# A change to a kernel

A Trainium2 kernel in raw Bass. Each change is traced through the code before it is run; then its result is given, and at the end why.

## The inputs

From the reference program:

~~~python
D_MODEL = 1024
BATCH = 1
SEQ = 512
DEPTH = 1
DEC_BATCH = 8
DEC_SEQ = 16
PAST_LEN = 512
CHUNK = 64
D_CONV = 1024
CONV_W = 3
N_RET_HEADS = 4
RET_DK = 256
RET_DV = 512
D_RET_QK = N_RET_HEADS * RET_DK
D_RET_V = N_RET_HEADS * RET_DV
D_FF = 2816
ROPE_BASE = 10000.0
LN_EPS = 1e-5
GN_EPS = 1e-6
ALPHA = (2 * DEPTH) ** 0.25
BETA = (8 * DEPTH) ** -0.25
SPLITS = (D_CONV, D_CONV, D_CONV, D_RET_QK, D_RET_QK, D_RET_V, D_RET_V, D_MODEL, D_MODEL)
D_IN = sum(SPLITS)
kernel_name = "hybrid_shortconv_retention_macaron_deepnorm_step"
_drawn_inputs = setup_inputs
def setup_inputs(seed: int = 0) -> dict:
    key = jax.random.key(seed)
    ks = jax.random.split(key, 24)
    f32 = jnp.float32
    def nrm(k, shape, scale):
        return jax.random.normal(k, shape, f32) * scale
    def gain(k):
        return 1.0 + nrm(k, (DEPTH, D_MODEL), 0.02)
    def bias(k):
        return nrm(k, (DEPTH, D_MODEL), 0.02)
    col_scale = jnp.concatenate([
        jnp.full((n,), BETA if i in (2, 5) else 1.0, f32) for i, n in enumerate(SPLITS)])
    return {
        "x_prompt": nrm(ks[0], (BATCH, SEQ, D_MODEL), 1.0),
        "x_sample": nrm(ks[1], (DEC_BATCH, DEC_SEQ, D_MODEL), 1.0),
        "cache_conv": nrm(ks[2], (DEPTH, DEC_BATCH, CONV_W - 1, D_CONV), 1.0),
        "state_ret": nrm(ks[3], (DEPTH, DEC_BATCH, N_RET_HEADS, RET_DK, RET_DV), 1.0),
        "ln1_g": gain(ks[4]),
        "ln1_b": bias(ks[5]),
        "ffn1_w_up": nrm(ks[6], (DEPTH, D_MODEL, 2 * D_FF), D_MODEL ** -0.5),
        "ffn1_w_down": nrm(ks[7], (DEPTH, D_FF, D_MODEL), BETA * D_FF ** -0.5),
        "w_in": nrm(ks[8], (DEPTH, D_MODEL, D_IN), D_MODEL ** -0.5) * col_scale,
        "conv_w": nrm(ks[9], (DEPTH, CONV_W, D_CONV), CONV_W ** -0.5),
        "w_conv_br": nrm(ks[10], (DEPTH, D_CONV, D_MODEL), BETA * D_CONV ** -0.5),
        "w_ret_br": nrm(ks[11], (DEPTH, D_RET_V, D_MODEL), BETA * D_RET_V ** -0.5),
        "w_out": nrm(ks[12], (DEPTH, D_MODEL, D_MODEL), BETA * D_MODEL ** -0.5),
        "ln2_g": gain(ks[13]),
        "ln2_b": bias(ks[14]),
        "ffn2_w_up": nrm(ks[15], (DEPTH, D_MODEL, 2 * D_FF), D_MODEL ** -0.5),
        "ffn2_w_down": nrm(ks[16], (DEPTH, D_FF, D_MODEL), BETA * D_FF ** -0.5),
        "ln3_g": gain(ks[17]),
        "ln3_b": bias(ks[18]),
    }
def setup_inputs(seed=0):
    import zlib
    import numpy as np
    out = dict(_drawn_inputs(seed))
    spreads = {}
    factors = {'ln2_g': 2.717, 'ln2_b': 2.836, 'ln3_g': 2.875, 'ln3_b': 2.903}
    for name, (base, spread) in spreads.items():
        noise = np.random.default_rng([zlib.crc32(name.encode()), seed]).standard_normal(out[name].shape)
        drawn = base * np.exp(spread * noise) if base else spread * noise
        out[name] = __import__('jax').numpy.asarray(drawn.astype(out[name].dtype))
    for name, factor in factors.items():
        out[name] = (out[name] * factor).astype(out[name].dtype)
    return out
~~~

## The kernel

This version passes the check below. Parts that the changes do not touch are left out, as marked.

~~~python
from contextlib import ExitStack
import concourse.bass as bass
import numpy as np
from concourse import mybir
D = 1024
NP, NS_, TS = 512, 8, 16
NT = NP + NS_ * TS
TT = NT // 128
PT = NP // 128
HALF = NT // 2
KT = D // 128
D_FF = 2816
FT = D_FF // 128
PAIRS = 10
GROUPS = (2, 4, 4, 4, 4, 4)
H, DK, DV = 4, 256, 512
PAST_LEN = 512
ALPHA = 2.0 ** 0.25
LN_EPS, GN_EPS = 1e-5, 1e-6
ROPE_BASE = 10000.0
EARLY = 3
LEAD = 1
X_PIECES = [(half, range(k, k + 2)) for half in range(2) for k in range(0, KT, 2)]
NSPL = 3
FFN_CHUNKS = 4 + FT
QUADS = 2 * PAIRS
NQRAW = 2
HEAD_CHUNKS = 16
# ... lines 29 to 32 left out
    def __init__(self, at=0):
        self.at = at
# ... lines 35 to 38 left out
    def add(self, k=1):
        self.at += k
A11, S12, A12, S3, A22, S4 = range(6)
# ... lines 42 to 78 left out
def build_layer(nc, a):
# ... lines 80 to 82 left out
    with ctx:
        def sb(name, shape, dt=f32):
            return ctx.enter_context(nc.sbuf_tensor(name, shape, dt))
        def sem(name):
            return ctx.enter_context(nc.semaphore(name))
        z = sb("z", [128, TT, D])
        xh_at = (nc.sbuf_base + 31) // 32 * 32
        xh = sb("xh", [128, KT, NT], f32r)
        xl_at = (nc.sbuf_base + 31) // 32 * 32
        xl = sb("xl", [128, KT, NT], f32r)
# ... lines 93 to 95 left out
        wl = nc.alloc_sbuf_tensor_at("wl", [128, NSPL, D], f32r, offset=raw_at)
        wh = sb("wh", [128, NSPL, D], f32r)
        ident = sb("ident", [128, 128])
        mv = sb("mv", [128, TT + 1, 2])
# ... lines 100 to 120 left out
        sig, h32 = fz.take("sig", [128, NT]), fz.take("h32", [128, NT])
# ... lines 122 to 129 left out
        hh = fm.take("hh", [128, max(GROUPS), NT], f32r)
        hl = fm.take("hl", [128, max(GROUPS), NT], f32r)
        xin = Region(h_at).take("xin", [128, KT, NT])
# ... lines 133 to 169 left out
        cm.at = sums_at
        mh, ml = cm.take("mh", [128, KT, NT], f32r), cm.take("ml", [128, KT, NT], f32r)
# ... lines 172 to 176 left out
        ps = ctx.enter_context(nc.psum_tensor("ps", [128, 8, 512], f32))
        raw_loaded = [sem(f"raw_loaded{i}") for i in range(NSPL)]
        hi_loaded = [sem(f"hi_loaded{i}") for i in range(NSPL)]
        chunk_split = sem("chunk_split")
        quad_loaded = [sem(f"quad_loaded{i}") for i in range(2 * NQRAW)]
        pool_sums, dve_sums = sem("pool_sums"), sem("dve_sums")
        quad_hi, quad_ready = sem("quad_hi"), sem("quad_ready")
        chain_full, chain_copied = sem("chain_full"), sem("chain_copied")
        y_full = sem("y_full")
        c22_made, quad_summed = sem("c22_made"), sem("quad_summed")
        sig_made, h_summed, h_hi = sem("sig_made"), sem("h_summed"), sem("h_hi")
        t_summed, t_hi, t_ready = sem("t_summed"), sem("t_hi"), sem("t_ready")
        chunk_used = sem("chunk_used")
        psum_full, psum_free = sem("psum_full"), sem("psum_free")
        x_in = [sem(f"x_in{n}") for n in range(len(X_PIECES))]
        consts_in, z_in, ln_in, table_in, rope_in, cache_in = (
            sem(n) for n in ("consts_in", "z_in", "ln_in", "table_in", "rope_in", "cache_in"))
        dve_step = sem("dve_step")
# ... lines 195 to 200 stand in the diff
        packed = sem("packed")
        keys_masked = sem("keys_masked")
        conv_ready = sem("conv_ready")
        state_in = [sem(f"state_in{i}") for i in range(4)]
        state_out = [sem(f"state_out{i}") for i in range(4)]
        z_saved, y_out, conv_out, sp_out = sem("z_saved"), sem("y_out"), sem("conv_out"), sem("sp_out")
        block = ctx.enter_context(nc.Block())
        def cols(k, w, of):
            return of[:, k * w:(k + 1) * w]
# ... lines 210 to 219 left out
        def four(v):
            return v.rearrange("p (a b) -> p a b", a=4)
# ... lines 222 to 227 left out
        def gated_parts(n):
            dp, pt = (n // 2, n % 2) if n < 4 else (n - 4, None)
            dvs = slice(2 * dp, 2 * dp + 2)
            if n < 4:
                def part(t):
# ... lines 233 to 243 left out
        def _(sync):
            ck, qk = Count(), Count()
            def load(n):
                for _ in range(n):
                    c = ck.at
                    if c >= NSPL:
                        sync.wait_ge(chunk_used, c - NSPL + 1)
                    sync.dma_start(raw[:, c % NSPL, :], a["weights"][c]).then_inc(raw_loaded[c % NSPL], 16)
                    ck.add()
            def load_quad(k):
                n, end = qk.at, QUADS * (k + 1)
                if n == end:
                    return
                for part, what in ((0, S3), (1, A22)):
                    slot = 2 * (n % NQRAW) + part
                    if n >= NQRAW:
                        sync.wait_ge(quad_ready, operand(n - NQRAW, what))
# ... lines 261 to 267 stand in the diff
                load_quad(k)
                load(3)
                for g in range(1, len(GROUPS)):
                    load(2)
                    load_quad(k)
                    load(1)
                    for _ in range(3):
                        load_quad(k)
                    load(1)
# ... lines 277 to 281 left out
        def _(pool):
            ck, hk, qk = Count(), Count(), Count()
            def high(n):
                while hk.at < min(n, CHUNKS):
                    c = hk.at
                    if c >= NSPL:
                        pool.wait_ge(chunk_used, c - NSPL + 1)
                    pool.dma_start(wh[:, c % NSPL, :], a["weights"][c]).then_inc(hi_loaded[c % NSPL], 16)
                    hk.add()
            def low():
                c = ck.at
                high(c + 1)
                r = c % NSPL
                pool.wait_ge(raw_loaded[r], 16 * (c // NSPL + 1))
                pool.wait_ge(hi_loaded[r], 16 * (c // NSPL + 1))
                pool.tensor_tensor(wl[:, r, :], raw[:, r, :], wh[:, r, :].bitcast(f32),
                                   ALU.subtract).then_inc(chunk_split, 1)
                ck.add()
            def sums(k):
# ... lines 301 to 306 left out
                if n:
                    pool.wait_ge(quad_ready, operand(n - 1, S12))
                pool.tensor_tensor(qs[:, 0, :], qraw[:, c0, 512:1024], qraw[:, c1, 512:1024],
                                   ALU.add).then_inc(pool_sums, 1)
                if n:
                    pool.wait_ge(quad_ready, operand(n - 1, S3))
                pool.tensor_tensor(qs[:, 2, :], qraw[:, c0, 0:512], qraw[:, c0, 512:1024],
# ... lines 314 to 322 stand in the diff
                sums(k)
                low()
                for g in range(1, len(GROUPS)):
                    high(ck(3))
                    for _ in range(3):
                        sums(k)
                        low()
                    sums(k)
                    low()
            ffn(0)
            for _ in range(H * HEAD_CHUNKS + 7 * KT):
                high(ck(2))
                low()
            ffn(1)
        @block.tensor
        def _(pe):
            ck, bk, hr, zr, hd, kc = (Count() for _ in range(6))
            owed = [False]
            def mm(out, lhs, rhs, start, stop, adds=False):
                ins = nc.tensor.matmul(out, lhs, rhs, start=start, stop=stop, skip_group_check=adds)
                if owed[0]:
                    owed[0] = False
                    ins.then_inc(chunk_used, 1)
                return ins
            def mm3(out, lhs, rhs, start, stop, adds=False):
                mm(out, lhs[1], rhs[0], start, False, adds)
                mm(out, lhs[0], rhs[1], False, False, adds)
                return mm(out, lhs[0], rhs[0], False, stop, adds)
# ... lines 351 to 356 left out
            def chunk():
                s = ck.at % NSPL
                ck.add()
                pe.wait_ge(chunk_split, ck())
                return s
            def unit(w_of, x_hi, x_lo, kts, x_wait=None, skipped=0):
                b = bank(2)
                for half in range(2):
                    c = slice(half * HALF, (half + 1) * HALF)
                    for k in range(kts):
                        if x_wait:
                            x_wait(half, k)
                        last = mm3(ps[:, b + half, 0:HALF], w_of(k), (x_hi[:, k, c], x_lo[:, k, c]),
                                   k == 0, k == kts - 1)
                    last.then_inc(psum_full, 1 + (skipped if half else 0))
            def by_halves(own, w_ofs, x, kts, before_half, chunk_each=False):
                for half in range(2):
                    before_half(half)
                    c = slice(half * HALF, (half + 1) * HALF)
                    for u, w_of in enumerate(w_ofs):
                        for k in range(kts):
                            last = mm3(ps[:, (own + 2 * u) % 8 + half, 0:HALF], w_of(k),
                                       (x[0][:, k, c], x[1][:, k, c]), k == 0, k == kts - 1)
                        if half == 1:
                            last.then_inc(psum_full, 2)
                            owed[0] = chunk_each
            def unit_of_chunk(x_hi=xh, x_lo=xl, x_wait=None):
                s = chunk()
                unit(lambda k: (cols(k, 128, wh[:, s, :]), cols(k, 128, wl[:, s, :])), x_hi, x_lo, KT, x_wait)
                owed[0] = True
            def natural(n_chunks, l_hi, l_lo, before=None, ends_stage=False, led=None):
                b0 = bk.at - LEAD if led is not None else bk.at
                def product(s, k, t):
                    if k == 0:
                        bank()
                    tok, kk = slice(t * 128, (t + 1) * 128), k % 2
                    last = mm3(ps[:, (b0 + t) % 8, :], (l_hi[:, k, tok], l_lo[:, k, tok]),
                               (cols(kk, 512, wh[:, s, :]), cols(kk, 512, wl[:, s, :])),
# ... lines 395 to 421 stand in the diff
                for t in range(LEAD):
                    b, tok = bank(), slice(t * 128, (t + 1) * 128)
                    for kk in range(2):
                        mm3(ps[:, b, :], (hh[:, kk, tok], hl[:, kk, tok]),
                            (cols(kk, 512, wh[:, s, :]), cols(kk, 512, wl[:, s, :])), kk == 0, False)
                return s
            def product(bank_at, slot, x, start):
                for k in range(4):
                    last = mm3(ps[:, bank_at, 0:HALF], (cols(k, 128, wqh[:, slot, :]), cols(k, 128, wql[:, slot, :])),
                               (x[0][:, k, :], x[1][:, k, :]), start and k == 0, k == 3, adds=not start)
                return last
# ... lines 433 to 438 left out
            def first_product(n):
                pe.wait_ge(quad_ready, operand(n, A11))
                roles[n] = bank_roles(bank(3))
                product(roles[n][0], SLOT[A11], b11, True).then_inc(chain_full, 1)
            def quad(n):
                led = None
# ... lines 445 to 447 left out
                if n % QUADS == 0:
                    pe.wait_ge(t_ready, 4 * (n // QUADS) + 4)
                pe.wait_ge(quad_ready, operand(n, S12))
                product(w, SLOT[S12], n1, True)
                pe.wait_ge(chain_copied, chained(n, P1))
                product(x, SLOT[S12] + 1, n2, False).then_inc(chain_full, 1)
                pe.wait_ge(quad_ready, operand(n, A12))
                product(y, SLOT[A12], b21, True).then_inc(y_full, 1)
                pe.wait_ge(chain_copied, chained(n, P6))
                pe.wait_ge(quad_ready, operand(n, S3))
                product(x, SLOT[S3], t3, False).then_inc(chain_full, 1)
                if n % 4 != 3:
                    first_product(n + 1)
                else:
                    led = lead_down()
                pe.wait_ge(chain_copied, chained(n, P7))
                pe.wait_ge(quad_ready, operand(n, A22))
                product(x, SLOT[A22], t4, False).then_inc(chain_full, 1)
                pe.wait_ge(c22_made, n + 1)
                pe.wait_ge(quad_ready, operand(n, S4))
                product(w, SLOT[S4], b22, False).then_inc(psum_full, 3)
                return led
            def x_piece(half, k):
                for n, (h, ks) in enumerate(X_PIECES):
                    if (half, k) == (h, ks[0]):
                        pe.wait_ge(x_ready, n + 1)
            def ffn(first):
# ... lines 475 to 478 left out
                n = 0 if first else QUADS
                for g, tiles in enumerate(GROUPS):
                    led = None
                    if g:
                        for q in range(4):
# ... lines 484 to 492 stand in the diff
                    zr.add()
                    pe.wait_ge(z_ready, zr())
                    for q in range(2):
                        b = bank()
                        for k in range(4):
                            last = nc.tensor.transpose(cols(k, 128, ps[:, b, :]),
                                                       cols(4 * q + k, 128, z[:, t, :]), ident[:, :])
                            if owed[0]:
                                owed[0] = False
                                last.then_inc(chunk_used, 1)
                        last.then_inc(psum_full, 1)
                pe.wait_ge(psum_free, bk())
# ... lines 505 to 517 left out
            def transposed(srcs, done=True):
                b = bank()
                for k, src in enumerate(srcs):
                    last = nc.tensor.transpose(cols(k, 128, ps[:, b, :]), src, ident[:, :])
                    if owed[0]:
                        owed[0] = False
                        last.then_inc(chunk_used, 1)
                last.then_inc(psum_full, 1)
# ... lines 526 to 528 left out
            def state_products(group, slots):
                for bb in slots:
                    kc.add()
                    pe.wait_ge(keys_masked, kc())
                    for d in range(2):
                        b = bank()
                        last = mm(ps[:, b, :], km[:, bb, d * 128:(d + 1) * 128],
                                  vp[:, (4 * group + bb) // 2, :], True, True)
                    last.then_inc(psum_full, 2)
            def cross(group, i):
# ... lines 539 to 546 left out
                for bb in range(4):
                    s = SC0[4] + 16 * (4 * group + bb)
                    last = mm(ps[32 * bb:32 * bb + 32, b, :], sc[:, s:s + 32], vs[:, :], False, True)
                last.then_inc(psum_full, 1)
            def head(i):
# ... lines 552 to 561 left out
                for j in range(TT):
# ... lines 563 to 566 left out
                    for d in range(2):
                        last = mm3(ps[:, b, at:at + n], (kh[:, d, kt], kl[:, d, kt]),
                                   (qh[:, d, q0:q0 + n], ql[:, d, q0:q0 + n]), d == 0, d == 1)
                    if j != 3:
                        last.then_inc(psum_full, 1)
# ... lines 572 to 576 left out
                for t in range(PT):
                    b = bank()
                    for j in range(t + 1):
                        c = SC0[j] + (t - j) * 128
                        last = mm3(ps[:, b, :], (sch[:, c:c + 128], scl[:, c:c + 128]),
                                   (vh[:, j, :], vl[:, j, :]), j == 0, j == t)
                    last.then_inc(psum_full, 1)
# ... lines 584 to 596 left out
                for d in range(2):
                    b = bank()
                    c = slice(d * 128, (d + 1) * 128)
                    for j in range(PT):
                        last = mm3(ps[:, b, :], (knh[:, j, c], knl[:, j, c]), (vh[:, j, :], vl[:, j, :]),
                                   j == 0, j == PT - 1)
                    last.then_inc(psum_full, 1)
                assert bk.at - u0 == U_OUT
                for m in range(4):
# ... lines 606 to 608 left out
                    if m == 0:
                        bank(4)
                        by_halves(bk.at - 4, w_ofs, (ogh, ogl), 4, lambda half: head_wait())
# ... lines 612 to 622 left out
            for i in range(H):
                head(i)
            for _ in range(3 * KT):
                unit_of_chunk()
            for _ in range(KT):
                unit_of_chunk()
                unit_of_chunk()
# ... lines 630 to 636 stand in the diff
        @block.scalar
        def _(act):
            bk, root, ad, sn, hi = (Count() for _ in range(5))
            roles, merged = {}, {}
            def result(ins):
                ad.add()
                ins.then_inc(act_done, 1)
            def copy(out, in_, **kw):
                return nc.scalar.activation(out, in_, ACT.Copy, **kw)
            def full(n=1):
                b = bk.at % 8
                bk.add(n)
                act.wait_ge(psum_full, bk())
# ... lines 650 to 653 left out
            def quad_hi_part(n, what):
                act.wait_ge(quad_loaded[2 * (n % NQRAW) + (what != A11)], 16 * (n // NQRAW + 1))
                if what == S12:
                    act.wait_ge(dve_sums, 2 * n + 1)
                if what == S3:
                    act.wait_ge(pool_sums, 2 * n + 2)
                if what == S4:
                    act.wait_ge(dve_sums, 2 * n + 2)
                hi.add()
                assert hi.at == operand(n, what)
                copy(quad_slot(wqh, what), quad_source(n, what)).then_inc(quad_hi, 1)
            def chain_copy(n, product, out, **kw):
                act.wait_ge(chain_full, chained(n, product))
# ... lines 667 to 684 stand in the diff
                if n % 2 == 0:
                    act.wait_ge(psum_free, merged[n])
                    act.wait_ge(h_ready, 2 * (n // QUADS + 1) + 2 * (n // 2))
                    nc.scalar.activation(quad_tile(1), c, ACT.Sigmoid).then_inc(sig_made, 1)
                else:
                    at = 2 * (n // 2 % 2)
                    act.wait_ge(h_summed, n // 2 + 1)
                    copy(by_tile(hh[:, at:at + 2, :]), c).then_inc(h_hi, 1)
# ... lines 693 to 724 left out
            def ffn(k):
                window(k)
                for g in range(1, len(GROUPS)):
                    for q in range(4):
                        quad(QUADS * k + 4 * (g - 1) + q)
                    bk.add(2 * TT)
            def roots(c0, c1):
# ... lines 732 to 750 stand in the diff
            act.dma_start(odd_even[:, :], a["odd_even"]).then_inc(consts_in, 16)
            act.dma_start(convw[:, :, :], a["conv_w"]).then_inc(cache_in, 16)
# ... lines 753 to 759 stand in the diff
            act.dma_start(sin[:, :], a["sin"]).then_inc(rope_in, 16)
            act.wait_ge(consts_in, 32)
            def dram_state(t, group, slot, i):
                return a[t][4 * group + slot, bass.ds(i, 1)].rearrange("o (k p) e -> p (o k) e", p=128)
            def state_load(i, group):
# ... lines 765 to 772 left out
            def masked_keys(group):
                for bb in range(4):
                    st = 4 * group + bb
                    copy(km[:, bb, :], kp[:, st // 2, :].bitcast(f32),
                         scale=odd_even[:, st % 2:st % 2 + 1]).then_inc(keys_masked, 1)
# ... lines 778 to 783 left out
            def head(i):
# ... lines 785 to 821 left out
                for half in range(2):
                    act.wait_ge(psum_full, bk(1 + half))
# ... lines 824 to 827 left out
                for n in range(6):
                    act.wait_ge(psum_free, bk(1))
                    hi, _, tmp, _ = gated_parts(n)
# ... lines 831 to 835 left out
                act.wait_ge(psum_full, bk(U_S1B + 4 - U_SP))
# ... lines 837 to 855 left out
            def merge(i):
                for j in range(4):
# ... lines 858 to 861 left out
                    result(nc.scalar.activation(two(cy[:, j % 2, :]), pair(b), ACT.Sigmoid))
                    bk.add(2)
            for i in range(2):
                merge(i)
            act.wait_ge(z_saved, 16)
            act.wait_ge(psum_free, bk())
# ... lines 868 to 874 stand in the diff
            roots(0, EARLY)
            roots(EARLY, TT)
            for t in range(TT):
                act.wait_ge(z_ready, 2 * TT + t + 1)
                dst = a["y_prompt"][t * 128:(t + 1) * 128, :] if t < PT else a["y_sample"]
                act.dma_start(dst, z[:, t, :]).then_inc(y_out, 16)
            act.wait_ge(y_out, 16 * TT)
            act.wait_ge(conv_out, 16)
            act.wait_ge(sp_out, 16 * H)
            for slot in range(4):
                act.wait_ge(state_out[slot], 32 * H)
        @block.vector
        def _(dve):
            bk, ad, st, hr, zr, root, lo = (Count() for _ in range(7))
            V = nc.vector
            def step(ins):
                st.add()
                ins.then_inc(dve_step, 1)
            def after():
                dve.wait_ge(dve_step, st())
            def full(n=1):
                b = bk.at % 8
                bk.add(n)
                dve.wait_ge(psum_full, bk())
                return b
            def act_result(n=1):
                ad.add(n)
                dve.wait_ge(act_done, ad())
            def tt(out, x, y, op):
                return V.tensor_tensor(out, x, y, op)
            def split(hi, lo, x):
                step(V.tensor_copy(hi, x))
                after()
                return tt(lo, x, hi.bitcast(f32), ALU.subtract)
            def quad_lo_part(n, what):
# ... lines 910 to 912 left out
                tt(quad_slot(wql, what), quad_source(n, what), quad_slot(wqh, what).bitcast(f32),
                   ALU.subtract).then_inc(quad_ready, 1)
            def second_sum(n):
                dve.wait_ge(pool_sums, 2 * n + 1)
                if n:
                    dve.wait_ge(quad_ready, operand(n - 1, S12))
                tt(qs[:, 1, :], qs[:, 0, :], quad_source(n, A11), ALU.add).then_inc(dve_sums, 1)
            def fourth_sum(n):
                dve.wait_ge(dve_sums, 2 * n + 1)
                if n:
                    dve.wait_ge(quad_ready, operand(n - 1, S4))
                tt(qs[:, 3, :], qs[:, 1, :], quad_source(n, A12), ALU.add).then_inc(dve_sums, 1)
            def x_sums(ffn):
# ... lines 926 to 929 left out
                tt(n1, b11, b12, ALU.subtract).then_inc(t_summed, 1)
                tt(t3, b22, b12, ALU.subtract).then_inc(t_summed, 1)
                dve.wait_ge(t_summed, t0 + 1)
                V.scalar_tensor_tensor(out=n2, in0=n1, scalar=-1.0, in1=b22, op0=ALU.mult,
                                       op1=ALU.subtract).then_inc(t_summed, 1)
                dve.wait_ge(t_summed, t0 + 3)
                V.scalar_tensor_tensor(out=t4, in0=n2, scalar=-1.0, in1=b21, op0=ALU.mult,
                                       op1=ALU.subtract).then_inc(t_summed, 1)
            def x_lo_parts(ffn):
                dve.wait_ge(t_summed, 4 * ffn + 4)
                for j, t in enumerate((0, 2, 1, 3)):
                    dve.wait_ge(t_hi, 4 * ffn + j + 1)
                    tt(tl[:, t, :], t32[:, t, :], th[:, t, :].bitcast(f32), ALU.subtract).then_inc(t_ready, 1)
            def plain_tile(u):
                act_result()
                b = full(2)
                s = two(sig[:, :])
                tt(s, pair(b), s, ALU.mult).then_inc(psum_free, 2)
                dve.wait_ge(psum_free, bk())
# ... lines 949 to 955 stand in the diff
                dve.wait_ge(h_hi, n // 2 + 1)
                tt(by_tile(hl[:, at:at + 2, :]), quad_tile(1), by_tile(h.bitcast(f32)),
                   ALU.subtract).then_inc(h_ready, 2)
            def quad(n):
                q, c = n % QUADS, quad_tile(n % 2)
                prepares, starts, ends = q + 1 < QUADS, q % 4 == 0, q % 4 == 3
                _, y, w = bank_roles(bk.at % 8)
# ... lines 963 to 976 left out
                tt(c[:, 3, :], pu[:, n % 2, 2, :], ps[:, w, 0:HALF], ALU.subtract).then_inc(c22_made, 1)
# ... lines 978 to 986 left out
                tt(c[:, 0:2, :], pu[:, n % 2, 0:2, :], ps[:, y:y + 2, 0:HALF], ALU.add).then_inc(psum_free, 3)
# ... lines 988 to 997 left out
            def ffn(k):
# ... lines 999 to 1004 left out
                quad_lo_part(n, A11)
                quad_lo_part(n, S12)
                plain_tile(1)
                for what in (A12, S3, A22, S4):
                    quad_lo_part(n, what)
# ... lines 1010 to 1023 stand in the diff
                    b = full()
                    zt = cols(half, 512, z[:, t, :])
                    V.scalar_tensor_tensor(out=zt, in0=ps[:, b, :], scalar=scale, in1=zt,
                                           op0=ALU.mult, op1=ALU.add).then_inc(psum_free, 1)
                dve.wait_ge(psum_free, bk())
            def inv_root(c0, c1, eps):
                var, r, inv, t = mv[:, c0:c1, 1], rt[:, 1, c0:c1], rt[:, 2, c0:c1], rt[:, 3, c0:c1]
                root.add()
                V.tensor_scalar(rt[:, 0, c0:c1], var, eps, None, ALU.add).then_inc(root_asked, 1)
# ... lines 1033 to 1043 left out
            def moments(half, tiles):
                for t in tiles:
                    step(V.bn_stats(stats[:, t, 6 * half:6 * half + 6], cols(half, 512, z[:, t, :])))
            def inv_deviation(tiles):
                after()
                for t in tiles:
                    step(V.bn_aggr(mv[:, t, :], stats[:, t, :]))
                after()
                inv_root(tiles[0], tiles[-1] + 1, LN_EPS / ALPHA ** 2)
            def scale_and_shift(tiles):
                for t in tiles:
                    step(V.scalar_tensor_tensor(out=z[:, t, :], in0=z[:, t, :], scalar=mv[:, t, 0:1],
                                                in1=lng[:, :], op0=ALU.subtract, op1=ALU.mult))
# ... lines 1057 to 1075 stand in the diff
                if transpose:
                    to_T(late)
            def to_T(tiles):
                for t in tiles:
                    for q in range(2):
                        b = full()
                        act_result()
                        part = slice(4 * q, 4 * q + 4), slice(t * 128, (t + 1) * 128)
                        tt(xl[:, part[0], part[1]], ps[:, b, :].rearrange("p (a b) -> p a b", a=4),
# ... lines 1085 to 1093 stand in the diff
            step(V.memset(yr, 0.0))
            step(V.memset(qx[:, :, 128:144], 0.0))
            step(V.memset(sc[:, 1408:1424], 0.0))
            step(V.memset(vp[96:128, :, :].bitcast(f32), 0.0))
            step(V.memset(kp[96:128, :, :].bitcast(f32), 0.0))
            dve.wait_ge(rope_in, 32)
# ... lines 1100 to 1113 left out
            def normalise(b, c, out):
                V.tensor_scalar(out, ps[:, b, :], mv[:, c, 0:1], rt[:, 2, c:c + 1],
                                ALU.subtract, ALU.mult).then_inc(psum_free, 1)
            def signal_head():
                after()
                V.memset(rt[:, 3, 5:6], 0.0).then_inc(head_ready, 1)
            def gated(n):
                b = full()
                _, _, tmp, silu = gated_parts(n)
# ... lines 1123 to 1129 left out
            def gated_lo(n):
                act_result()
                hi, lo, tmp, _ = gated_parts(n)
                step(tt(lo, tmp, hi.bitcast(f32), ALU.subtract))
            def head(i):
                u0 = bk.at
                dve.wait_ge(psum_full, bk(2))
# ... lines 1137 to 1141 left out
                for t in range(TT):
# ... lines 1143 to 1145 left out
                    tt(lo, ps[:, b, :], hi.bitcast(f32), ALU.subtract).then_inc(psum_free, 1)
                for t in range(TT):
# ... lines 1148 to 1150 left out
                    split(hi, lo, kd[:, t % 2, :]).then_inc(psum_free, 1)
# ... lines 1152 to 1237 left out
            for slot in range(4):
                dve.wait_ge(state_out[slot], 32 * H)
            dve.wait_ge(sp_out, 16 * H)
            dve.wait_ge(cache_in, 32)
            step(V.memset(upr[:, :, 0:2], 0.0))
            def conv(i):
                for jj in range(4):
# ... lines 1245 to 1276 left out
                    split(one(zh[:, f, :]), one(zl[:, f, :]), cz[:, 0, :]).then_inc(conv_ready, 1)
            for i in range(2):
                conv(i)
            def merge(i):
                for jj in range(4):
# ... lines 1282 to 1284 left out
                    dve.wait_ge(conv_ready, i * 4 + (KT + jj))
# ... lines 1286 to 1288 left out
                    step(tt(two(csb[:, s, :]), pair(b), two(csb[:, s, :]), ALU.mult))
                    after()
                    tt(cz[:, 0, :], cz[:, 0, :], csb[:, s, :], ALU.add).then_inc(psum_free, 2)
                    dve.wait_ge(psum_free, bk())
                    split(one(mh[:, f, :]), one(ml[:, f, :]), cz[:, 0, :]).then_inc(conv_ready, 1)
            for i in range(2):
# ... lines 1295 to 1304 stand in the diff
    f = np.float32
    lg = np.log(f(1.0) - f(2.0) ** (f(-5.0) - np.arange(H, dtype=f))).astype(f)
    k = np.arange(128)
    t = np.zeros((H, 128, HT_W), f)
    scale = f(DK ** -0.5)
    for h in range(H):
        diff = np.arange(NP)[None, :] - k[:, None]
        t[h, :, HT_S:HT_S + NP] = np.where(diff >= 0, np.exp(lg[h] * np.maximum(diff, 0).astype(f)), 0) * scale
# ... lines 1313 to 1321 left out
def rope_tables():
    f = np.float32
    half = DK // 2
# ... lines 1325 to 1337 left out
def weight_chunks(ffn1_up, ffn1_down, w_in, w_conv, w_ret, w_out, ffn2_up, ffn2_down):
# ... lines 1339 to 1341 left out
    def t_unit(w, c):
        out.append(tiled(w[:, c:c + 128], 128))
    def natural(w, c, k0, k1):
        for k in range(k0, k1, 2):
            out.append(tiled(w[k * 128:(k + 2) * 128, c:c + 512], 512))
    def ffn(up, down):
        f0 = 0
        for tiles in GROUPS:
# ... lines 1350 to 1357 stand in the diff
    for h in range(H):
        for first in (q + h * DK, k + h * DK):
            t_unit(w_in, first)
            t_unit(w_in, first + 128)
        natural(w_in, v + h * DV, 0, KT)
# ... lines 1363 to 1373 left out
    for half in range(2):
# ... lines 1375 to 1419 left out
~~~

## The check

Each version is built for the chip and then run in the instruction-level simulator with its race detector on. The run must end, and the outputs must be finite and agree with the reference within bounds. A version can fail by a data race, a semaphore race, a deadlock, NaN or inf, wrong values, a read of memory that it has not written, or a refusal by the build. The simulator fills memory that was never written with NaN and refuses most reads of bytes that still belong to an earlier tile.

## Change 1, to the kernel above

~~~diff
--- before.py
+++ after.py
@@ -195,6 +195,8 @@
         act_done = sem("act_done")
         x_ready = sem("x_ready")
         h_ready = sem("h_ready")
+        plain_summed = sem("plain_summed")
+        x_kept = sem("x_kept")
         z_ready = sem("z_ready")
         root_asked = sem("root_asked")
         head_ready = sem("head_ready")
@@ -261,7 +263,15 @@
                     sync.dma_start(qraw[:, slot, :], a["quads"][2 * n + part]).then_inc(quad_loaded[slot], 16)
                 qk.add()
             def ffn(k):
-                load(3)
+                load(1)
+                if k == 0:
+                    for n in range(len(X_PIECES) // 2):
+                        sync.wait_ge(x_in[n], 16)
+                load(1)
+                if k == 0:
+                    for n in range(len(X_PIECES) // 2, len(X_PIECES)):
+                        sync.wait_ge(x_in[n], 16)
+                load(1)
                 if k == 1:
                     sync.wait_ge(conv_ready, 2 * KT)
                 load_quad(k)
@@ -314,9 +324,18 @@
                                    ALU.add).then_inc(pool_sums, 1)
                 qk.add()
             def ffn(k):
-                high(ck(3))
-                for _ in range(3):
-                    low()
+                high(ck(1))
+                if k == 0:
+                    for n in range(len(X_PIECES) // 2):
+                        pool.wait_ge(x_in[n], 16)
+                high(ck(2))
+                low()
+                if k == 0:
+                    for n in range(len(X_PIECES) // 2, len(X_PIECES)):
+                        pool.wait_ge(x_in[n], 16)
+                high(ck(2))
+                low()
+                low()
                 sums(k)
                 low()
                 low()
@@ -395,27 +414,53 @@
                                k == 0, k == 2 * n_chunks - 1)
                     if k == 2 * n_chunks - 1:
                         last.then_inc(psum_full, 1)
-                for c in range(n_chunks - 2 * ends_stage):
+                for c in range(n_chunks - 3 * ends_stage):
                     leads = led is not None and c == 0
                     s = led if leads else chunk()
-                    if before and not leads:
-                        before(c)
                     for kk in range(2):
+                        if before and not leads:
+                            before(2 * c + kk)
                         for t in range(LEAD if leads else 0, TT):
                             product(s, 2 * c + kk, t)
                     owed[0] = True
                 if ends_stage:
                     slots = []
                     for tiles in (range(EARLY), range(EARLY, TT)):
-                        for n in range(2):
-                            c = n_chunks - 2 + n
+                        for n in range(3):
+                            c = n_chunks - 3 + n
                             if tiles[0] == 0:
                                 slots.append(chunk())
-                                before(c)
+                                before(2 * c + 1)
                             for t in tiles:
                                 for kk in range(2):
                                     product(slots[n], 2 * c + kk, t)
                             owed[0] = tiles[0] > 0
+            def last_down(led, h0):
+                b0 = bk.at - LEAD
+                def product(s, half, k, t):
+                    at = (t + 3 * half) if t < EARLY else 2 * EARLY + 2 * half + (t - EARLY)
+                    if k == 0 and (half or t >= LEAD):
+                        pe.wait_ge(psum_free, b0 + at - 7)
+                    tok, kk = slice(t * 128, (t + 1) * 128), k % 2
+                    last = mm3(ps[:, (b0 + at) % 8, :], (hh[:, k, tok], hl[:, k, tok]),
+                               (cols(kk, 512, wh[:, s, :]), cols(kk, 512, wl[:, s, :])), k == 0, k == 3)
+                    if k == 3:
+                        last.then_inc(psum_full, 1)
+                for kk in range(2):
+                    for t in range(LEAD, TT):
+                        product(led, 0, kk, t)
+                owed[0] = True
+                parts = [(chunk(), 1, 0)]
+                for tiles in (range(EARLY), range(EARLY, TT)):
+                    for n, (half, k0) in enumerate(((1, 0), (0, 2), (1, 2))):
+                        if tiles[0] == 0 and n:
+                            parts.append((chunk(), half, k0))
+                            pe.wait_ge(h_ready, h0 + 4)
+                        for t in tiles:
+                            for kk in range(2):
+                                product(parts[n][0], half, k0 + kk, t)
+                        owed[0] = tiles[0] > 0
+                bk.add(2 * TT - LEAD)
             def lead_down():
                 pe.wait_ge(h_ready, hr(2))
                 s = chunk()
@@ -484,9 +529,12 @@
                             led = quad(n)
                             n += 1
                     h0 = hr.at
-                    for half in range(2):
-                        natural(tiles // 2, hh, hl, lambda c: pe.wait_ge(h_ready, h0 + 2 * c + 2),
-                                ends_stage=g == len(GROUPS) - 1 and half == 1, led=None if half else led)
+                    if g < len(GROUPS) - 1:
+                        for half in range(2):
+                            natural(tiles // 2, hh, hl, lambda k: pe.wait_ge(h_ready, h0 + k + 1),
+                                    led=None if half else led)
+                    else:
+                        last_down(led, h0)
                     hr.add(tiles)
             def to_T(tiles):
                 for t in tiles:
@@ -630,7 +678,7 @@
                 pe.wait_ge(conv_ready, KT)
                 unit_of_chunk(zh, zl)
             for half in range(2):
-                natural(4, mh, ml, lambda c: pe.wait_ge(conv_ready, KT + 2 * c + 2), ends_stage=half == 1)
+                natural(4, mh, ml, lambda k: pe.wait_ge(conv_ready, KT + k + 1), ends_stage=half == 1)
             begin_stage()
             ffn(False)
             assert ck.at == CHUNKS
@@ -667,18 +715,26 @@
                 copy(out, ps[:, roles[n][0], 0:HALF], **kw).then_inc(chain_copied, 1)
             def first_copy(n):
                 chain_copy(n, P1, pu[:, n % 2, 0, :])
+            def plain_hi(n):
+                act.wait_ge(plain_summed, n + 1)
+                result(copy(hh[:, n % 2, :], h32[:, :]))
             def window(ffn):
                 for j, t in enumerate((0, 2, 1, 3)):
                     act.wait_ge(t_summed, 4 * ffn + j + 1)
                     copy(th[:, t, :], t32[:, t, :]).then_inc(t_hi, 1)
+                n = QUADS * ffn
                 b = full(2)
                 result(nc.scalar.activation(two(sig[:, :]), pair(b), ACT.Sigmoid))
                 bk.add(2)
-                for what in range(6):
-                    quad_hi_part(QUADS * ffn, what)
+                quad_hi_part(n, A11)
+                quad_hi_part(n, S12)
+                plain_hi(2 * ffn)
+                for what in (A12, S3, A22, S4):
+                    quad_hi_part(n, what)
                 act.wait_ge(psum_free, bk())
                 b = full(2)
                 result(nc.scalar.activation(two(sig[:, :]), pair(b), ACT.Sigmoid))
+                plain_hi(2 * ffn + 1)
                 bk.add(2 + 2 * TT)
             def gate(n):
                 c = quad_tile(n % 2)
@@ -732,19 +788,26 @@
                 root.add()
                 act.wait_ge(root_asked, root())
                 result(nc.scalar.activation(rt[:, 1, c0:c1], rt[:, 0, c0:c1], ACT.Sqrt))
-            def roots_and_to_T():
+            def roots_and_to_T(keeps):
                 for tiles in (range(EARLY), range(EARLY, TT)):
                     roots(tiles[0], tiles[-1] + 1)
-                    to_T(tiles)
-            def to_T(tiles):
+                    to_T(tiles, keeps)
+            def to_T(tiles, keeps):
                 for t in tiles:
                     for q in range(2):
                         b = full()
-                        result(copy(xh[:, 4 * q:4 * q + 4, t * 128:(t + 1) * 128],
-                                    ps[:, b, :].rearrange("p (a b) -> p a b", a=4)))
+                        part = slice(4 * q, 4 * q + 4), slice(t * 128, (t + 1) * 128)
+                        x = four(ps[:, b, :])
+                        if keeps:
+                            copy(xin[:, part[0], part[1]], x).then_inc(x_kept, 1)
+                        result(copy(xh[:, part[0], part[1]], x))
             for n, (half, ks) in enumerate(X_PIECES):
                 c, f = slice(half * HALF, (half + 1) * HALF), slice(ks[0], ks[-1] + 1)
                 act.dma_start(xin[:, f, c], a["x_T"][:, f, c]).then_inc(x_in[n], 16)
+            for n, (half, ks) in enumerate(X_PIECES):
+                c, f = slice(half * HALF, (half + 1) * HALF), slice(ks[0], ks[-1] + 1)
+                act.wait_ge(x_in[n], 16)
+                result(copy(xh[:, f, c], xin[:, f, c]))
             act.dma_start(z[:, 0:PT, :], a["x_prompt"].rearrange("(t p) d -> p t d", p=128)).then_inc(z_in, 16)
             act.dma_start(z[:, PT, :], a["x_sample"]).then_inc(z_in, 16)
             act.dma_start(ident[:, :], a["ident"]).then_inc(consts_in, 16)
@@ -753,7 +816,7 @@
             act.dma_start(cache[:, :, :, :], a["cache"]).then_inc(cache_in, 16)
             ffn(0)
             ln_load(1)
-            roots_and_to_T()
+            roots_and_to_T(False)
             act.wait_ge(z_ready, TT)
             act.dma_start(a["z_scratch"], z[:, :, :]).then_inc(z_saved, 16)
             act.dma_start(cos[:, :], a["cos"]).then_inc(rope_in, 16)
@@ -868,7 +931,7 @@
             act.dma_start(z[:, :, :], a["z_scratch"]).then_inc(z_in, 16)
             act.dma_start(a["conv_state"], cout[:, :, :, :]).then_inc(conv_out, 16)
             bk.add(2 * TT)
-            roots_and_to_T()
+            roots_and_to_T(True)
             act.wait_ge(z_ready, 2 * TT)
             ffn(1)
             ln_load(3)
@@ -949,7 +1012,9 @@
                 b = full(2)
                 tt(two(h32[:, :]), pair(b), s, ALU.mult).then_inc(psum_free, 2)
                 dve.wait_ge(psum_free, bk())
-                split(hh[:, u, :], hl[:, u, :], h32[:, :]).then_inc(h_ready, 1)
+                V.memset(mv[:, TT, 0:1], 0.0).then_inc(plain_summed, 1)
+                act_result()
+                tt(hl[:, u, :], h32[:, :], hh[:, u, :].bitcast(f32), ALU.subtract).then_inc(h_ready, 1)
             def h_lo_part(n):
                 at = 2 * (n // 2 % 2)
                 h = hh[:, at:at + 2, :]
@@ -1010,14 +1075,15 @@
                 second_sum(n + 1)
                 fourth_sum(n + 1)
                 hr.add(2)
+                dve.wait_ge(z_in, 32)
                 down(0.5 / ALPHA, 0)
                 down(0.5 / ALPHA, 1)
                 for g in range(1, len(GROUPS)):
                     for q in range(4):
                         quad(n)
                         n += 1
-                    down(0.5 / ALPHA, 0)
                     if g < len(GROUPS) - 1:
+                        down(0.5 / ALPHA, 0)
                         down(0.5 / ALPHA, 1)
             def down(scale, half, tiles=range(TT)):
                 for t in tiles:
@@ -1057,19 +1123,28 @@
                     after()
                     V.scalar_tensor_tensor(out=z[:, t, :], in0=z[:, t, :], scalar=rt[:, 2, t:t + 1],
                                            in1=lnb[:, :], op0=ALU.mult, op1=ALU.add).then_inc(z_ready, 1)
-            def end_stage(k, scale, transpose=True):
+            def end_stage(k, scale, transpose=True, after_ffn=True):
                 early, late = range(EARLY), range(EARLY, TT)
-                moments(0, range(TT))
+                if not after_ffn:
+                    moments(0, range(TT))
+                else:
+                    for t in early:
+                        down(scale, 0, [t])
+                        moments(0, [t])
                 for t in early:
                     down(scale, 1, [t])
                     moments(1, [t])
                 inv_deviation(early)
                 dve.wait_ge(ln_in, 32 * k)
                 scale_and_shift(early[:2])
+                if after_ffn:
+                    down(scale, 0, late)
                 down(scale, 1, late)
                 scale_and_shift(early[2:])
                 if transpose:
                     to_T(early)
+                if after_ffn:
+                    moments(0, late)
                 moments(1, late)
                 inv_deviation(late)
                 scale_and_shift(late)
@@ -1085,9 +1160,8 @@
                            xh[:, part[0], part[1]].bitcast(f32), ALU.subtract).then_inc(psum_free, 1)
             for n, (half, ks) in enumerate(X_PIECES):
                 c, f = slice(half * HALF, (half + 1) * HALF), slice(ks[0], ks[-1] + 1)
-                dve.wait_ge(x_in[n], 16)
-                split(xh[:, f, c], xl[:, f, c], xin[:, f, c]).then_inc(x_ready, 1)
-            dve.wait_ge(z_in, 32)
+                act_result()
+                tt(xl[:, f, c], xin[:, f, c], xh[:, f, c].bitcast(f32), ALU.subtract).then_inc(x_ready, 1)
             ffn(0)
             end_stage(1, 0.5 / ALPHA)
             dve.wait_ge(z_saved, 16)
@@ -1295,10 +1369,9 @@
                 merge(i)
             dve.wait_ge(z_in, 48)
             down(1.0 / ALPHA, 0)
-            end_stage(2, 1.0 / ALPHA)
+            end_stage(2, 1.0 / ALPHA, after_ffn=False)
             dve.wait_ge(psum_free, bk())
-            step(tt(xin[:, :, :], xh[:, :, :].bitcast(f32), xl[:, :, :].bitcast(f32), ALU.add))
-            after()
+            dve.wait_ge(x_kept, 2 * TT)
             ffn(1)
             end_stage(3, 0.5 / ALPHA, transpose=False)
 def decay_tables():
@@ -1350,8 +1423,13 @@
             for f in range(2 if f0 == 0 else 0):
                 t_unit(up, f * 128)
                 t_unit(up, D_FF + f * 128)
-            for half in range(2):
-                natural(down, half * 512, f0, f0 + tiles)
+            if f0 + tiles < FT:
+                for half in range(2):
+                    natural(down, half * 512, f0, f0 + tiles)
+            else:
+                for f in (f0, f0 + 2):
+                    for half in range(2):
+                        natural(down, half * 512, f, f + 2)
             f0 += tiles
     cb, cc, ch, q, k, v, g, gc, gr = np.cumsum([0, D, D, D, H * DK, H * DK, H * DV, H * DV, D])
     ffn(ffn1_up, ffn1_down)
~~~

### Trace

1. Hunks in the diff's order.
 - Semaphores `plain_summed` and `x_kept` are added.
 - Sync and Pool `ffn`: the first three chunk loads are spread out with waits on `x_in`.
 - PE `natural`: `before` goes from per chunk to per k, and `ends_stage` holds 3 chunks. New `last_down` serves the last group, with PSUM positions 0..9 and banks mod 8.
 - PE `ffn` and the `mh, ml` calls change to match.
 - ACT: `plain_hi` writes `hh` from `h32`; `to_T(keeps)` also writes `xin`; ACT makes the `xh` pieces at the start.
 - DVE: `plain_tile` signals through a memset of `mv[:, TT, 0:1]`; `z_in` wait moves into `ffn`; `end_stage` takes over the last half-0 `down`; the `xin` sum is replaced by a wait on `x_kept`.
 - `weight_chunks`: the last group is ordered pair first, then half.

2. Loads. Sync still loads 1+1+1 chunks. Pool has `high(ck(1))` fetch chunk 0, `high(ck(2))` fetch 1, `low()` 0, `high(ck(2))` with `ck.at`=1 fetch 2, then two lows. Three lows as before. The `x_in` waits depend only on ACT DMAs issued at ACT's start, with no wait ahead of them. Each piece has its own semaphore and full count 16. No cycle.

3. Start pieces. ACT waits `x_in[n]`, copies to `xh`, and increments `act_done`; DVE's `act_result()` waits counts 1..8 and then reads `xin` and `xh`. DVE no longer waits for the DMA itself, but ACT's wait precedes the counted copy. Covered.

4. `natural`, h waits. Group 0 has tiles=2 and one chunk: k=0 waits h0+1, k=1 waits h0+2, and each plain tile adds 1. A group of four gains 2 per pair: k=2 waits h0+3, which only h0+4 meets. The led chunk skips `before`, but `lead_down` waited `hr(2)`. For `mh`, k waits KT+k+1, one increment per tile. Half 1's waits are already met.

5. `natural` with `ends_stage`, n_chunks=4. c=0 runs in the plain loop, so k=0 takes the five banks there; c=1,2,3 are held in three slots. Can chunk 3 arrive? It needs chunk 0's `chunk_used`; `owed[0] = True` after c=0 fires on the first matmul of chunk 1. Chunk 1 and chunk 2 occupy other slots and need nothing of chunk 0. The late pass releases each in turn.

6. `last_down`, chunks. The weights are emitted as (f0, half 0), (f0, half 1), (f0+2, half 0), (f0+2, half 1). The kernel consumes led=(0,0), then (1,0), (0,2), (1,2). They agree. Led is released on the first matmul of (1,0), which frees the slot for (1,2). `pe.wait_ge(h_ready, h0 + 4)` precedes every use of k=2,3.

7. `last_down`, banks. With EARLY=3, half 0 t=0..2 take 0,1,2; half 1 take 3,4,5; late half 0 take 6,7; late half 1 take 8,9. `b0` is the lead's position.
 - In the led pass t=1..4 wait for b0-6, b0-5, b0-1, b0: the last is met when the final quad frees its three banks.
 - Half 1 early waits b0-4..b0-2.
 - Positions 8 and 9 return to the banks of 0 and 1 and wait b0+1, b0+2. Those fulls were signalled earlier in the PE stream, and DVE takes them first. No cycle.
 - The signalling order is 0,1,2; 3,4,5; 6,7; 8,9. `bk.add(2 * TT - LEAD)` adds 9 to the lead's 1, total 10.

8. DVE `end_stage`. Down order is half 0 early, half 1 early, half 0 late, half 1 late: positions 0..9 exactly. `ffn` skips both downs for the last group, so no count doubles. Each `down` ends on `psum_free, bk()`, so the following `moments` sees finished `z`. Late half-0 moments now follow late downs. For stage 2, `after_ffn=False` keeps the earlier `down(1.0 / ALPHA, 0)` and `moments(0, range(TT))`. ACT still skips 2*TT per group.

9. Moved `z_in` wait. The first DVE touch of `z` is `down(0.5 / ALPHA, 0)`, directly after the wait for 32, which covers both loads. In ffn(1) the count is already 48.

10. `plain_tile`. DVE writes `h32`, waits `psum_free` to its own total, so the product has landed, then the memset raises `plain_summed`. ACT waits n+1 with n=2*ffn+u, giving 1,2 then 3,4; `hh[:, n % 2]` is slot u. ACT's counted results run sigmoid, copy, sigmoid, copy, and DVE consumes them in that order. DVE overwrites `h32` for u=1 only after ACT's copy for u=0 is counted. `mv` has TT+1 columns, so index TT is in bounds.

11. Could ACT's `hh` write hit `xin` still being read? The two are both taken in the h area, so overlap is possible. `window` has waited all four `t_summed` counts, so the sums from x are done; DVE's `xl` reads precede `x_ready`, PE's unit and the `psum_full` that ACT waited on. Ordered.

12. Deadlock question: ACT places `plain_hi(2 * ffn)` behind `quad_hi_part(n, S12)`, which waits `dve_sums` 2n+1. DVE's `plain_tile(0)` now waits for that copy. If `second_sum(n)` stood behind `plain_tile(0)`, this would be a cycle. The first lines of DVE's `ffn` (999 to 1004) are left out. The remaining inputs close: Pool's first sums in `ffn(0)` need only the quad load and three lows, and those need no plain result. For ffn(1) the third chunk needs the last earlier chunk's release, which the transposes give. For u=1, `plain_tile(1)` follows A11 and S12 low parts, while ACT passes A12..S4 first; S4 needs `dve_sums` 2n+2, again in or before the omitted lines, since only `quad_lo_part` stands between. This stays open on the page; no printed line shows a cycle.

13. `xin` kept in stage 2. ACT writes `xin` after `psum_full` of a transpose. In the PE stream the transposes follow all products of `mh, ml`, and the Trainium skill's TensorE page states that matmuls complete in program order. So even an overlap of `mh` with `xin` is safe. DVE's merge reads precede the `conv_ready` counts PE waited on. The outgoing `cout` DMA was not waited on by the old `xin` writer either, and an overlap would have raced in the passing version. `x_kept` reaches 5*2=10=2*TT before ffn(1).

14. The kept copy and the `xh` copy read one bank on ACT. DVE touches that bank after the second's `act_done`. Is the first read finished then? The PSUM page gives ScalarE's queue as strict FIFO, and the second copy streams the same bank after the first. PE reuse waits on DVE's `psum_free`. Both operands are fp32 reads from PSUM into SBUF, legal for ACT.

15. Weighing. Counts, banks, chunk order and lifetimes agree. The riskiest new access is position 8 of `last_down` in a reused bank, closed by `pe.wait_ge(psum_free, b0 + at - 7)`. The residual risk is step 12's order in omitted lines; `plain_hi` standing after S12 fits a DVE that forms the sums first. The forecast is a pass.

Verdict before the run: it passes the check (chance of passing: 80 in 100).

### Result

The version deadlocked.

~~~text
DeadlockException: Deadlock detected!
simulate(): machine quiescent with 29 timeline(s) still parked — deadlock:
  core 0 I-11088: parked on SemWait { wait: SyncWait { sync_type: semaphore, id: 106, ant_name: Some("chunk_split"), wait_mode: sem_ge_imm, wait_value: Some(146), wait_reg: None }, receive_overhead_ns: 12 }
  core 0 I-1472: parked on SemWait { wait: SyncWait { sync_type: semaphore, id: 126, ant_name: Some("chunk_used"), wait_mode: sem_ge_imm, wait_value: Some(144), wait_reg: None }, receive_overhead_ns: 8 }
  core 0 I-15300: parked on SemWait { wait: SyncWait { sync_type: semaphore, id: 150, ant_name: Some("root_asked"), wait_mode: sem_ge_imm, wait_value: Some(11), wait_reg: None }, receive_overhead_ns: 8 }
[cut]
~~~

## Trying a fix

The message shows parked waits for `chunk_split` 146, `chunk_used` 144 and `root_asked` 11; the rest is cut. Before `ffn(1)` there are 26 + 64 + 56 = 146 chunks, indices 0 to 145. Stage 2's last `natural` now holds 143, 144 and 145, because the change replaced `2 * ends_stage` by `3 * ends_stage`. The tensor engine takes 145 through `chunk()` before its late pass can release 143. Pool's last round, `ck.at` 145, runs `high(ck(2))` first. That fetches chunk 146 and waits `chunk_used` 144, the release of 143, before `low()` splits 145: a cycle. The repair here is to split a chunk before waiting to prefetch its successor. Reordering the two keeps the three held chunks. `last_down` is safe: in the last group Pool fetches nothing past 25 before splitting 25.

~~~diff
--- before.py
+++ after.py
@@ -351,6 +351,6 @@
             ffn(0)
             for _ in range(H * HEAD_CHUNKS + 7 * KT):
-                high(ck(2))
                 low()
+                high(ck(1))
             ffn(1)
         @block.tensor
~~~

Pool's split of 145 now needs only `chunk_used` 143, which the first product of chunk 143 gives. The prefetch of 146 follows it, and the late pass supplies 144. `low()` itself fetches its chunk when that is still missing, so the counts stay whole and each slot keeps its release wait. The remaining risk lies in code the run had not reached: the kept `xin` copies over left-out regions and the second `ffn`, whose `last_down` already ran once. Chance of passing: 84 in 100.

The patched version passed the check.

The patched version passed the check; it was not run on a chip. The pass confirms the cycle and shows that the code after it, the second `ffn` included, completes with correct outputs. The patch cures the fault and keeps the three held chunks. It changes the order on all 120 trips of the loop, though only the last needed it: Pool now issues the next chunk's fetch behind the current split.

## Why change 1 failed

The deciding rule comes from the code: Pool's waits run in program order, so a prefetch wait that stands ahead of `low()` also holds back the split. A chip would hang too; the Trainium skill's hang page names an unsatisfiable set of semaphore waits as a cause.

Before the change only chunks 144 and 145 were held. The first matmul of chunk 144 released 143 before PE asked for 145, so the prefetch ahead of the last split could always proceed.

The trace in hindsight. Step 5 raised the right question, "Can chunk 3 arrive?", and closed it with "It needs chunk 0's `chunk_used`". It checked the slot of the held chunk and assumed that its split follows once its data can load. It never ran Pool's loop `for _ in range(H * HEAD_CHUNKS + 7 * KT)`, which is printed and which the change left alone.

Step 2 looked only at the `ffn` part of Pool and wrote "No cycle" from the `x_in` waits alone.

Step 12 left a different cycle open, around `plain_hi` and `dve_sums`. The failing run had gone far past the first `ffn`, and the patched version keeps those lines, so it was not a fault. Step 15 named that residue and the reused bank as the risks and did not mention the prefetch.

To carry over. When a consumer starts to hold one more slot of a ring before it releases any, run the producer's last trip before that stage's end with numbers, including prefetches for the next stage that stand on the same queue ahead of the work still needed. A ring of three slots, all held, leaves no room for a prefetch to wait in front of the last split.
